# A change to a kernel

A Trainium2 kernel in raw Bass. Each change is traced through the code before it is run; then its result is given, and at the end why.

## The inputs

From the reference program:

~~~python
D_MODEL = 2048
BATCH = 1
SEQ = 256
DEPTH = 1
CHUNK = 64
RET_WIDTH = D_MODEL // 2
RET_HEADS = 8
RET_HEAD_DIM = RET_WIDTH // RET_HEADS
SSM_WIDTH = D_MODEL - RET_WIDTH
SSM_GROUP = 16
SSM_GROUPS = SSM_WIDTH // SSM_GROUP
SSM_STATE = 64
D_FF = -(-8 * D_MODEL // (3 * 256)) * 256
IN_WIDTH = 4 * RET_WIDTH + SSM_WIDTH
ROPE_BASE = 10000.0
EPS = 1e-6
kernel_name = "hybrid_retention_s5_block"
_drawn_inputs = setup_inputs
def setup_inputs(seed: int = 0) -> dict:
    key = jax.random.key(seed)
    ks = jax.random.split(key, 24)
    f32 = jnp.float32
    L = DEPTH
    def nrm(k, shape, scale):
        return jax.random.normal(k, shape, f32) * scale
    def gain(k, shape):
        return 1.0 + 0.02 * jax.random.normal(k, shape, f32)
    n = jnp.arange(SSM_STATE, dtype=f32)
    return {
        "x": nrm(ks[0], (BATCH, SEQ, D_MODEL), 1.0),
        "norm_mix_g": gain(ks[1], (L, D_MODEL)),
        "w_in": nrm(ks[2], (L, D_MODEL, IN_WIDTH), D_MODEL ** -0.5),
        "ret_gn_g": gain(ks[3], (L, RET_WIDTH)),
        "ssm_a_re": -0.5 + 0.01 * nrm(ks[4], (L, SSM_GROUPS, SSM_STATE), 1.0),
        "ssm_a_im": math.pi * n + 0.01 * nrm(ks[5], (L, SSM_GROUPS, SSM_STATE), 1.0),
        "ssm_log_dt": jax.random.uniform(ks[6], (L, SSM_GROUPS), f32, math.log(1e-3), math.log(1e-1)),
        "ssm_b_re": nrm(ks[7], (L, SSM_GROUPS, SSM_STATE, SSM_GROUP), (2 * SSM_GROUP) ** -0.5),
        "ssm_b_im": nrm(ks[8], (L, SSM_GROUPS, SSM_STATE, SSM_GROUP), (2 * SSM_GROUP) ** -0.5),
        "ssm_c_re": nrm(ks[9], (L, SSM_GROUPS, SSM_GROUP, SSM_STATE), (2 * SSM_STATE) ** -0.5),
        "ssm_c_im": nrm(ks[10], (L, SSM_GROUPS, SSM_GROUP, SSM_STATE), (2 * SSM_STATE) ** -0.5),
        "ssm_d": nrm(ks[11], (L, SSM_WIDTH), 1.0),
        "ssm_w_glu": nrm(ks[12], (L, SSM_WIDTH, SSM_WIDTH), SSM_WIDTH ** -0.5),
        "ssm_b_glu": nrm(ks[13], (L, SSM_WIDTH), 0.01),
        "ssm_out_g": gain(ks[14], (L, SSM_WIDTH)),
        "w_out": nrm(ks[15], (L, D_MODEL, D_MODEL), D_MODEL ** -0.5),
        "norm_ffn_g": gain(ks[16], (L, D_MODEL)),
        "w_gate": nrm(ks[17], (L, D_MODEL, D_FF), D_MODEL ** -0.5),
        "w_up": nrm(ks[18], (L, D_MODEL, D_FF), D_MODEL ** -0.5),
        "w_down": nrm(ks[19], (L, D_FF, D_MODEL), D_FF ** -0.5),
        "norm_final_g": gain(ks[20], (D_MODEL,)),
    }
def setup_inputs(seed=0):
    import zlib
    import numpy as np
    out = dict(_drawn_inputs(seed))
    spreads = {}
    factors = {'norm_mix_g': 2.801,
     'ret_gn_g': 54.652,
     'ssm_a_re': 200.0,
     'ssm_b_glu': 45.616,
     'ssm_out_g': 100.96,
     'norm_ffn_g': 18.974,
     'norm_final_g': 23.685,
     'ssm_a_im': 44.008,
     'ssm_log_dt': 45.848,
     'ssm_b_re': 61.48,
     'ssm_b_im': 60.192,
     'ssm_c_re': 60.696,
     'ssm_c_im': 61.384}
    for name, (base, spread) in spreads.items():
        noise = np.random.default_rng([zlib.crc32(name.encode()), seed]).standard_normal(out[name].shape)
        drawn = base * np.exp(spread * noise) if base else spread * noise
        out[name] = __import__('jax').numpy.asarray(drawn.astype(out[name].dtype))
    for name, factor in factors.items():
        out[name] = (out[name] * factor).astype(out[name].dtype)
    return out
~~~

## The kernel

This version passes the check below. Parts that the changes do not touch are left out, as marked.

~~~python
from contextlib import ExitStack
import numpy as np
import concourse.bass as bass
from concourse import mybir
P = 128
D_MODEL = 2048
SEQ = 256
TOK = SEQ // P
CHUNK = 64
HEADS = 8
HEAD_DIM = 128
RET_W = D_MODEL // 2
GROUPS, STATE, CH = 64, 64, 16
D_FF = -(-8 * D_MODEL // (3 * 256)) * 256
IN_W = 5 * RET_W
KB = D_MODEL // P
NCOL = 512
EPS = 1e-6
LOC, NCH = 8, 32
KPAD = 2 * LOC - 1
RAW = 4
SPL = 4
CK = 2 * NCOL
GRP = KB // 2
IN_COLS = [8, 9, 4, 5, 0, 2, 1, 3, 6, 7]
N_IN = len(IN_COLS) * GRP
N_GLU = 8
N_OUT = 16
GLU0 = N_IN
RET0 = GLU0 + N_GLU
SSM0 = RET0 + N_OUT
FFN0 = SSM0 + N_OUT
FG = D_FF // NCOL
LOOP0 = FFN0 + 2 * GRP
TURN = 3 * GRP
TAIL0 = LOOP0 + TURN * (FG - 1)
# ... lines 37 to 40 left out
V_MIX, V_FFN, V_BGLU, V_OUTG, V_RETG, V_SGN, V_TURN, V_COUNT = 0, 16, 32, 40, 48, 56, 58, 59
N_VEC = V_COUNT + 32
BG = 8
NB = GROUPS // BG
# ... lines 45 to 50 left out
U_TR = (12, 19)
WB_AT = (13, 15, 18, 20, 22, 24, 26, 28)
TR_AT = (15, 17, 21, 23, 25, 27, 29, 31)
V_AT = (21, 23, 25, 27, 29, 31, 33, 35)
LAST_V_AT = V_AT[-1] + 2
# ... lines 56 to 62 left out
K_AT = (33, 38, 40, 44, 49, 52, 57, 62)
Y_AT = (43, 47, 49, 53, 57, 65, 67, 71)
# ... lines 65 to 76 left out
Y1T_MM = (70, 72, 74, 76)
Y1T_OUT = (74, 76, 78, 80)
Y1T_AT = (79, 84)
GLU_ORDER = ((0, 0), (1, 0), (0, 1), (1, 1), (2, 0), (2, 1), (3, 0), (3, 1))
GLU_END = (3, 4, 6, 8)
# ... lines 82 to 87 stand in the diff
        return ctx.enter_context(nc.sbuf_tensor(name, shape, dt))
    def overlay(*layers):
        made, size = {}, 0
        for layer in layers:
            with ExitStack() as scope:
                for name, shape, dt in layer:
                    made[name] = scope.enter_context(nc.sbuf_tensor(name, shape, dt))
                size = max(size, sum(4 * int(np.prod(s[1:])) for _, s, _ in layer))
        sb("room_" + layers[0][0][0], [P, size // 4])
        return made
    def sem(name):
        return ctx.enter_context(nc.semaphore(name))
    with ctx:
        raw = sb("raw", [P, RAW, CK])
        w_hi = sb("w_hi", [P, SPL, CK], F32R)
        w_lo = sb("w_lo", [P, SPL, CK], F32R)
# ... lines 104 to 114 left out
        x2, state, swapped, kT, warm = (m[k] for k in ("x2", "state", "swapped", "kT", "warm"))
# ... lines 116 to 119 left out
        m = overlay([("u_loc", [P, GROUPS, NCH], F32)],
                    [("ffE_hi", [P, 4, SEQ], F32R), ("ffE_lo", [P, 4, SEQ], F32R)])
        u_loc, ffE_hi, ffE_lo = (m[k] for k in ("u_loc", "ffE_hi", "ffE_lo"))
        m = overlay(
            [("v", [P, TOK, RET_W], F32), ("sg", [P, TOK, RET_W], F32)],
            [("below_uT", [P, TOK, RET_W], F32), ("uT", [P, 8, SEQ], F32)],
            [("below_cosB", [P, TOK, RET_W], F32), ("cosB", [P, HALF, NCH], F32), ("sinB", [P, HALF, NCH], F32)],
            [("below_y1", [P, TOK, RET_W], F32), ("y1", [P, 2, LOC, HB, 2, CH], F32)],
            [("x_tok", [P, TOK, D_MODEL], F32)],
            [("g_final", [P, D_MODEL], F32)],
        )
# ... lines 131 to 146 stand in the diff
             ("wb0", [P, BG, LOC, CH], F32), ("below_wb1", [P, P], F32),
             ("wb1", [P, BG, LOC, CH], F32), ("wb2", [P, BG, LOC, CH], F32)],
            [("xT", [P, KB, SEQ], F32)],
            [("y1B_hi", [P, 4, SEQ], F32R), ("y1B_lo", [P, 4, SEQ], F32R), ("between", [P, 8, SEQ], F32),
             ("y1A_hi", [P, 4, SEQ], F32R), ("y1A_lo", [P, 4, SEQ], F32R)],
            [("h2B_hi", [P, 8, SEQ], F32R), ("h2B_lo", [P, 8, SEQ], F32R)],
        )
        y1A_hi, y1A_lo, y1B_hi, y1B_lo, cl, k_tab, decays, wb_t, xT, h2B_hi, h2B_lo = (
            m[k] for k in ("y1A_hi", "y1A_lo", "y1B_hi", "y1B_lo", "cl", "k_tab", "decays", "wb_t", "xT",
# ... lines 156 to 161 stand in the diff
            [("dec", [P, 2, TOK, SEQ], F32), ("sT", [P, 2, TOK, SEQ], F32)],
        )
        wbT, dec, sT = (m[k] for k in ("wbT", "dec", "sT"))
        cl_slots = [cl[:, i] for i in range(CBUF)] + [m["cl_extra"][:]]
        cl_t = sb("cl_t", [P, BG, LOC + 1, CH])
        kst = sb("kst", [P, 2, 2, KPAD * CH])
        vec = sb("vec", [P, N_VEC])
        ident = sb("ident", [P, P])
        ones = sb("ones", [P, 1])
        par = sb("par", [P, 3, GROUPS])
        dsk = sb("dsk", [P, GROUPS // 4])
# ... lines 173 to 180 left out
        ss4 = sb("ss4", [P, 2, 4, TOK])
        rstd = sb("rstd", [P, 5, TOK])
# ... lines 183 to 186 left out
        ps = ctx.enter_context(nc.psum_tensor("ps", [P, 8, NCOL], F32))
        R_MIX, R_SSM, R_FFN, R_FIN = range(4)
# ... lines 189 to 200 left out
        d_vec, d_par, d_rope, d_dsk, d_ident, d_xres, d_gfin, d_out = (sem(n) for n in (
            "d_vec", "d_par", "d_rope", "d_dsk", "d_ident", "d_xres", "d_gfin", "d_out"))
        names = (
            "high_done low_done pe_done xh_ready xl_ready proj_free dve_step pool_step angles_ready turn_step decays_ready scanned state_ready "
            "const_ready warm_ready table_ready c_ready ss_ready rstd_mix_ready rstd_ssm_ready rstd_ffn_ready rstd_fin_ready dt_ready trig_in_ready "
# ... lines 206 to 212 stand in the diff
        block = ctx.enter_context(nc.Block())
        def in_col(n):
            return IN_COLS[n // GRP]
        def chunk_source(n):
# ... lines 217 to 219 left out
            elif n < RET0:
                pair, half_ = GLU_ORDER[n - GLU0]
                return A["ssm_w_glu"][4 * P * half_:4 * P * (half_ + 1), SEQ * pair:SEQ * (pair + 1)
# ... lines 223 to 254 left out
        def _(sp):
            def load(n, src, turn=None):
                slot = n % RAW
                if turn is not None:
                    sp.wait_ge(S["low_done"], turn * TURN + (n - RAW + 1))
                elif n >= RAW:
                    sp.wait_ge(S["low_done"], n - RAW + 1)
                glu = turn is None and GLU0 <= n < RET0
                sp.dma_start((raw4 if glu else raw2)[:, slot], src).then_inc(d_raw[slot], 16)
            def load_decay(h):
                if h < 2:
                    sp.wait_ge(S["y_mm"], 3)
                else:
                    sp.wait_ge(S["sT_ready"], h - 1)
                sp.dma_start(dec[:, h % 2], A["decay"][h]).then_inc(d_dec[h % 2], 16)
            def before(n):
                if n < KB // 2:
                    sp.dma_start(xT[:, 2 * n:2 * n + 2], A["xT"][:, 2 * n:2 * n + 2]).then_inc(d_xT[n], 16)
                for t in range(TOK):
                    if n == 6 + 2 * t:
                        sp.dma_start(x_tok[:, t], A["x_tok"][:, t]).then_inc(d_xtok[t], 16)
                if n == 9:
                    sp.dma_start(ident[:], A["ident"]).then_inc(d_ident, 16)
                if n == 10:
                    sp.dma_start(b_re[:, 0:GROUPS], A["bc"][:, 0]).then_inc(d_b, 16)
                    sp.dma_start(b_im[:], A["bc"][:, 1]).then_inc(d_b, 16)
                if n == 13:
                    sp.dma_start(c_tab[:], A["bc"][:, 2:4]).then_inc(d_c, 16)
# ... lines 283 to 289 stand in the diff
                    if n == DECAY_LOAD[h]:
                        load_decay(h)
                if n == GLU0 + 9:
                    sp.wait_ge(S["y1T_mm"], 4)
                    sp.wait_ge(S["score_mm"], HEADS)
                    sp.dma_start(x2[:], A["x_tok"]).then_inc(d_xres, 16)
# ... lines 296 to 298 left out
            sp.wait_ge(S["ret_ready"], 2)
            sp.dma_start(g_final[:], A["g_final"]).then_inc(d_gfin, 16)
            with sp.Fori(0, FG - 1) as j:
                for c in range(TURN):
                    if c < 2 * GRP:
                        w = A["w_gate"] if c < GRP else A["w_up"]
                        k = 2 * (c % GRP)
                        src = w[k * P:(k + 2) * P, bass.ds((j + 1) * NCOL, NCOL)]
                    else:
                        col, k = divmod(c - 2 * GRP, 2)
                        src = A["w_down"][bass.ds(j * (4 * P) + 2 * k * P, 2 * P), col * NCOL:(col + 1) * NCOL]
                    load(LOOP0 + c, src.rearrange("(b p) n -> p b n", p=P), turn=j)
            for c in range(GRP):
                col, k = divmod(c, 2)
# ... lines 313 to 324 stand in the diff
                if turn is None:
                    act.wait_ge(d_raw[n % RAW], 16 * (n // RAW + 1))
                    if n >= SPL:
                        act.wait_ge(S["pe_done"], n - SPL + 1)
                    s = n
                else:
                    s = at
                    act.wait_ge(d_raw[s % RAW], turn * (16 * TURN // RAW) + 16 * (s // RAW + 1))
                    act.wait_ge(S["pe_done"], turn * TURN + (s - SPL + 1))
                nc.scalar.activation(w_hi[:, s % SPL], raw[:, s % RAW], ACT.Copy).then_inc(S["high_done"], 1)
# ... lines 335 to 344 left out
            nc.scalar.activation(half[:, 0:1], warm[:, 0:1], ACT.Copy).then_inc(S["table_ready"], 1)
            def ret_out(p):
                act.wait_ge(S["head_mm"], 2 * p + 2)
                nc.scalar.activation(ret[:, 2 * p:2 * p + 2].rearrange("p h s -> p (h s)"), ps[:, 7],
                                     ACT.Copy).then_inc(S["out_free"], 1)
            def turn_table(h, step):
# ... lines 351 to 354 left out
                else:
# ... lines 356 to 360 left out
                    else:
                        act.wait_ge(S["const_ready"], 1)
# ... lines 363 to 371 left out
            def side(n):
                gi, r = divmod(n - 4 - (GRP - 1), GRP)
                if n in (9, 10):
# ... lines 375 to 378 left out
                    nc.scalar.activation(ps[:, 4:8], x_tok[:, t].rearrange("p (a b) -> p a b", a=4), ACT.Square,
                                         accum_out=ss[:, R_MIX, t:t + 1]).then_inc(S["ss_ready"], 1)
                if n == 16:
                    act.wait_ge(d_c, 16)
                    for x, scale in ((0, vec[:, V_SGN + 1:V_SGN + 2]), (1, -1.0)):
                        c_flat = c_tab[:, x].rearrange("p g c -> p (g c)")
                        nc.scalar.activation(c_flat, c_flat, ACT.Copy, scale=scale).then_inc(S["c_ready"], 1)
                if n == 8:
                    act.wait_ge(S["trig_in_ready"], 1)
                    nc.scalar.activation(scr[:, 6], scr[:, 4], ACT.Sin).then_inc(S["trig_ready"], 1)
                    nc.scalar.activation(scr[:, 7], scr[:, 4], ACT.Sin, scale=0.5).then_inc(S["trig_ready"], 1)
                evac = (n - 4 - (GRP - 1)) // GRP if r == 0 and n != SG_DUE - 5 else 8 if n == SG_DUE else -1
                if 0 <= evac < len(IN_COLS):
# ... lines 392 to 396 left out
                    for t in range(TOK):
                        src = ps[:, 2 * (gi % 2) + t]
                        scale = rstd[:, R_MIX, t:t + 1]
                        half_ = (c % 2) * NCOL
# ... lines 401 to 406 left out
                        else:
                            dst, func = qs[:, t], ACT.Copy
                            if gi == 4 and t == 0:
                                act.wait_ge(S["wb_ready"], NB)
# ... lines 411 to 414 left out
                        nc.scalar.activation(dst, src, func, scale=scale).then_inc(S["proj_free"], 1)
                for h in range(2):
                    if n == U_TR[h] + 4:
                        act.wait_ge(S["uT_mm"], h + 1)
                        nc.scalar.activation(uT[:, 4 * h:4 * h + 4].rearrange("p (a b) s -> p a (b s)", a=2),
                                             ps[:, 4:6], ACT.Copy).then_inc(S["u_copied"], 1)
# ... lines 421 to 484 left out
                for h in range(2):
                    if n == Y1T_AT[h]:
                        act.wait_ge(S["y1T_ready"], 2 * h + 2)
                        act.wait_ge(S["y_mm"], NB)
# ... lines 489 to 501 left out
            def y1T_out(r):
                h, part = divmod(r, 2)
                act.wait_ge(S["y1T_mm"], r + 1)
                if r == 0:
                    act.wait_ge(S["cl_ready"], NB)
# ... lines 507 to 516 left out
            def glu_half(q):
                act.wait_ge(S["zT_ready"], q + 1)
                nc.scalar.activation(sqT[:, 4 * q:4 * q + 4], zT[:, 4 * q:4 * q + 4], ACT.Square
                                     ).then_inc(S["sqT_ready"], 1)
                for c in range(4):
                    c8 = 4 * q + c
                    nc.scalar.activation(actB_hi[:, c8], zT[:, c8], ACT.Copy,
                                         scale=vec[:, V_OUTG + c8:V_OUTG + c8 + 1]).then_inc(S["ssm_hi"], 1)
            def ret_high(q):
                for p in (2 * q, 2 * q + 1):
                    act.wait_ge(S["retT_mm"], p + 1)
                    for h in range(2):
                        nc.scalar.activation(actA_hi[:, 2 * p + h], ps[:, 4 + p, SEQ * h:SEQ * (h + 1)], ACT.Copy,
                                             scale=vec[:, V_RETG + 2 * p + h:V_RETG + 2 * p + h + 1]
                                             ).then_inc(S["ret_hi"], 1)
            def h2_high(c):
                act.wait_ge(S["h2_mm"], c + 1)
                for k in range(4):
                    kb = 4 * c + k
                    src = ps[:, 4 + 2 * (c % 2) + k // 2, SEQ * (k % 2):SEQ * (k % 2 + 1)]
                    nc.scalar.activation(h2(kb, 0), src, ACT.Copy, scale=vec[:, V_FFN + kb:V_FFN + kb + 1]
                                         ).then_inc(S["h2_hi"], 1)
            def x2_square(c):
                act.wait_ge(S["cols_added"], 5 + c)
                for t in range(TOK):
                    if c or t:
                        act.wait_ge(S["x2_sq"], 2 * c + t)
                    nc.scalar.activation(sqT[:, 0:2].rearrange("p a s -> p (a s)"),
                                         x2[:, t, NCOL * c:NCOL * (c + 1)], ACT.Square,
                                         accum_out=ss4[:, 0, c, t:t + 1]).then_inc(S["x2_sq"], 1)
# ... lines 547 to 555 left out
            def silu(chunks):
                act.wait_ge(S["pe_done"], chunks)
                for t in range(TOK):
                    nc.scalar.activation(ff_act[:, t], ps[:, t], ACT.Silu, scale=rstd[:, R_FFN, t:t + 1]
                                         ).then_inc(S["silu_ready"], 1)
# ... lines 561 to 568 left out
            def turn(j, last=False):
                for c in range(SPL, TURN + SPL):
                    high(None, turn=j, at=LOOP0 + c)
                    if c == GRP + SPL - 1:
                        ffT_high(j + 1)
                        silu(j * TURN + (LOOP0 + GRP))
                    if last and c == 2 * GRP + 8:
                        act.wait_ge(S["ffT_mm"], FG)
                        nc.scalar.activation(ffE_hi[:].rearrange("p (a b) s -> p a (b s)", a=2), ps[:, 0:2], ACT.Copy
                                             ).then_inc(S["ffT_hi_ready"], 1)
            with act.Fori(0, FG - 2) as j:
                turn(j)
# ... lines 581 to 600 stand in the diff
            def link(ins):
                steps[0] += 1
                ins.then_inc(S["dve_step"], 1)
                dve.wait_ge(S["dve_step"], steps[0])
            tt, ts, stt = nc.vector.tensor_tensor, nc.vector.tensor_scalar, nc.vector.scalar_tensor_tensor
            def low(n, turn=None, at=None):
                if turn is None:
                    dve.wait_ge(S["high_done"], n + 1)
                    s = n
                else:
                    s = at
                    dve.wait_ge(S["high_done"], turn * TURN + (s + 1))
                tt(w_lo[:, s % SPL], raw[:, s % RAW], w_hi[:, s % SPL].bitcast(F32), ALU.subtract
                   ).then_inc(S["low_done"], 1)
# ... lines 615 to 631 left out
            def angles():
# ... lines 633 to 640 left out
                ts(scr[:, 4], scr[:, 10], -3.1415925, 3.1415925, ALU.max, ALU.min).then_inc(S["trig_in_ready"], 1)
# ... lines 642 to 676 left out
            def s5_powers(done):
# ... lines 678 to 691 left out
                nc.vector.memset(b_re[:, GROUPS], 0.0).then_inc(S["b_pad_ready"], 1)
# ... lines 693 to 812 left out
            def y1_low(q):
                dve.wait_ge(S["y1T_hi_ready"], q + 1)
                hi, lo = y1T_parts[q]
                tt(lo[:], y1T[:, 4 * q:4 * q + 4], hi[:].bitcast(F32), ALU.subtract).then_inc(S["y1T_lo_ready"], 1)
            def glu_half(q):
                dve.wait_ge(S["sig_ready"], 4 * q + 4)
                at = slice(4 * q, 4 * q + 4)
                tt(zT[:, at], zT[:, at], y1T[:, at], ALU.mult).then_inc(S["zT_ready"], 1)
                dve.wait_ge(S["ssm_hi"], 4 * q + 4)
                dve.wait_ge(S["zT_ready"], q + 1)
                for c in range(4 * q, 4 * q + 4):
                    gain_low(actB_lo[:, c], zT[:, c], V_OUTG + c, actB_hi[:, c]).then_inc(S["ssm_lo"], 1)
            def ret_low(q):
                for p in (2 * q, 2 * q + 1):
                    dve.wait_ge(S["ret_hi"], 2 * p + 2)
                    for h in range(2):
                        gain_low(actA_lo[:, 2 * p + h], ps[:, 4 + p, SEQ * h:SEQ * (h + 1)], V_RETG + 2 * p + h,
                                 actA_hi[:, 2 * p + h]).then_inc(S["ret_lo"], 1)
            def h2_low(c):
                for k in range(4):
                    kb = 4 * c + k
                    if k % 2 == 0:
                        dve.wait_ge(S["h2_hi"], kb + 2)
                    src = ps[:, 4 + 2 * (c % 2) + k // 2, SEQ * (k % 2):SEQ * (k % 2 + 1)]
                    gain_low(h2(kb, 1), src, V_FFN + kb, h2(kb, 0)).then_inc(S["h2_lo"], 1)
            def out_col_ret(c):
                if c == 0:
                    dve.wait_ge(d_xres, 16)
                dve.wait_ge(S["pe_done"], RET0 + 4 * (c + 1))
                cols = x2[:, :, NCOL * c:NCOL * (c + 1)]
                b0 = 2 * (c % 2)
                tt(cols, ps[:, b0:b0 + 2], cols, ALU.add).then_inc(S["cols_added"], 1)
            def out_col_ssm(c):
# ... lines 846 to 848 left out
                dve.wait_ge(S["cols_added"], c + 1)
# ... lines 850 to 852 left out
                last.then_inc(S["cols_added"], 1)
            def ff(count, chunks):
                dve.wait_ge(S["pe_done"], chunks)
                dve.wait_ge(S["silu_ready"], count * 2)
                for t in range(TOK):
                    last = stt(ff_act[:, t], ps[:, 2 + t], rstd[:, R_FFN, t:t + 1], ff_act[:, t], ALU.mult, ALU.mult)
                last.then_inc(S["ff_ready"], 1)
# ... lines 860 to 864 left out
            def down_col(chunks, before, c):
                dve.wait_ge(S["pe_done"], chunks)
                dve.wait_ge(S["cols_added"], before)
                b0 = 6 - 2 * (c % 2)
                cols = x2[:, :, NCOL * c:NCOL * (c + 1)]
                tt(cols, ps[:, b0:b0 + 2], cols, ALU.add).then_inc(S["cols_added"], 1)
            def side(n):
# ... lines 872 to 890 left out
                for b in range(NB):
# ... lines 892 to 895 left out
                    if n == K_AT[b] + 4:
                        dve.wait_ge(S["kpsum_free"], b + 1)
                        diag = kst_w[:, b % 2, :, LOC - 1]
                        tt(diag, diag, dtmp[:, 2 * b:2 * b + 2], ALU.add).then_inc(S["kst_ready"], 1)
# ... lines 900 to 908 left out
                for q in range(2):
                    if n == Y1T_AT[q]:
                        y1_low(q)
                    if n == NORM_AT[q]:
                        normalise(q)
                    if n == GLU0 + GLU_END[2 * q + 1] + 3:
# ... lines 915 to 921 stand in the diff
                if r == 0 and 0 <= c < 4:
                    out_col_ret(c)
                if r == 0 and 4 <= c < 8:
                    out_col_ssm(c - 4)
                c, r = divmod(n - (SSM0 + 9), 4)
# ... lines 927 to 930 left out
            for n in range(LOOP0 + SPL):
# ... lines 932 to 939 left out
            def turn(j, last=False):
                for c in range(SPL, TURN + SPL):
# ... lines 942 to 946 left out
                    if last and c == 2 * GRP + 8:
                        dve.wait_ge(S["ffT_hi_ready"], FG)
                        tt(ffE_lo[:].rearrange("p (a b) s -> p a (b s)", a=2), ps[:, 0:2],
                           ffE_hi[:].rearrange("p (a b) s -> p a (b s)", a=2).bitcast(F32), ALU.subtract
                           ).then_inc(S["ffT_lo_ready"], 1)
                    if c >= 2 * GRP + 5 and c % 2:
                        col = (c - 2 * GRP - 5) // 2
                        down_col(j * TURN + (LOOP0 + 2 * GRP + 2 * col + 2), j * 4 + (col + 5), col)
# ... lines 955 to 992 stand in the diff
            def link(ins):
                steps[0] += 1
                ins.then_inc(S["pool_step"], 1)
                pool.wait_ge(S["pool_step"], steps[0])
            tt, ts = nc.gpsimd.tensor_tensor, nc.gpsimd.tensor_scalar
            def rsqrt(dst, src, ready, width=TOK):
                tt(dst, src, half[:, 0:width], ALU.pow).then_inc(ready, 1)
            pool.wait_ge(S["table_ready"], 1)
            nc.gpsimd.memset(half[:], -0.5)
            nc.gpsimd.memset(ones[:], 1.0)
            nc.gpsimd.memset(decays[:, :, 0], 0.0)
            nc.gpsimd.memset(kst_w[:, 0, :, 0:LOC - 1], 0.0)
            nc.gpsimd.memset(kst_w[:, 1, :, 0:LOC - 1], 0.0).then_inc(S["const_ready"], 1)
# ... lines 1006 to 1017 left out
            def u_local(h):
                pool.wait_ge(S["u_copied"], h + 1)
# ... lines 1020 to 1035 left out
            def load_k(b):
                pool.wait_ge(d_kst[b % 2], 16 * (b // 2 + 1))
                if b == 0:
                    pool.wait_ge(S["wb_mm"], NB)
# ... lines 1040 to 1058 left out
            for q in range(2):
                if q == 0:
                    for b in range(6, NB):
# ... lines 1062 to 1064 left out
                at = slice(8 * q, 8 * q + 8)
                link(ts(rv[:, at], mv[:, at, 1], 1.0, EPS, ALU.mult, ALU.add))
                rsqrt(rret[:, at], rv[:, at], S["rret_ready"], 8)
            pool.wait_ge(S["ssq_ready"], 1)
            rsqrt(rstd[:, R_SSM], ss[:, R_SSM], S["rstd_ssm_ready"])
            for c in range(1, 4):
                pool.wait_ge(S["x2_sq"], 2 * c + 2)
# ... lines 1072 to 1083 stand in the diff
        @block.tensor
        def _(pe):
            mm, tr = nc.tensor.matmul, nc.tensor.transpose
            def three(o, x_hi, x_lo, h, l, first, last):
                mm(o, x_hi, h, start=first, stop=False)
                mm(o, x_hi, l, start=False, stop=False)
                return mm(o, x_lo, h, start=False, stop=last)
            def column_chunk(n, s, blocks, banks, first, last):
                for k in range(2):
                    at = slice(NCOL * k, NCOL * (k + 1))
                    hi, lo = blocks[k]
                    for t in range(TOK):
                        tok = slice(P * t, P * (t + 1))
                        ins = three(ps[:, banks + t], hi[:, tok], lo[:, tok], w_hi[:, s, at], w_lo[:, s, at],
# ... lines 1098 to 1105 stand in the diff
                return [(act_block(kb + k, 0), act_block(kb + k, 1)) for k in range(2)]
            def h2_pair(kb):
                return [(h2(kb + k, 0), h2(kb + k, 1)) for k in range(2)]
            def ff_pair(hi, lo, kb):
                return [(hi[:, kb + k], lo[:, kb + k]) for k in range(2)]
            def u_transposes(h):
# ... lines 1112 to 1114 left out
                    pe.wait_ge(d_ident, 16)
                else:
                    pe.wait_ge(S["wbT_ready"], sum(t < U_TR[1] for t in TR_AT))
                for blk in range(4 * h, 4 * h + 4):
                    for t in range(TOK):
# ... lines 1120 to 1137 stand in the diff
                    pe.wait_ge(S["b_pad_ready"], 1)
                    pe.wait_ge(S["wbT_ready"], NB)
                else:
                    pe.wait_ge(S["kpsum_free"], b)
                if K_BANK[b] == 6:
                    pe.wait_ge(S["v_free"], 2 * NB)
                for g in range(BG):
                    h, q = divmod(g, 4)
                    gg = BG * b + g
                    ins = mm(ps[32 * q:32 * q + 32, K_BANK[b], P * h:P * (h + 1)],
# ... lines 1148 to 1150 left out
            def inputs_back(b):
                pe.wait_ge(S["vt_ready"], 2 * b + 2)
                if b:
                    pe.wait_ge(S["v_free"], 2 * b)
                for x in range(2):
                    for a in range(2):
                        ins = tr(ps[:, 6, P * (2 * x + a):P * (2 * x + a + 1)], vt[:, a, STATE * x:STATE * x + P],
                                 ident[:])
                ins.then_inc(S["vT_mm"], 1)
            def chunk_inputs(b):
                pe.wait_ge(S["wbT_ready"], b + 1)
                if b % HB == 0:
                    pe.wait_ge(d_u[b // HB], 16 * LOC)
# ... lines 1164 to 1207 left out
            def y_batch(b):
                pe.wait_ge(S["state_ready"], b // HB + 1)
                pe.wait_ge(d_ktab[b % TBUF], 16 * LOC * (b // TBUF + 1))
                if b:
                    pe.wait_ge(S["y1_ready"], b)
                else:
                    pe.wait_ge(S["vt_ready"], 2 * NB)
                if Y_BANK[b] == 6:
                    pe.wait_ge(S["kpsum_free"], NB)
# ... lines 1217 to 1226 left out
            def y1_transposes(r):
                h, part = divmod(r, 2)
# ... lines 1229 to 1237 left out
            def ret_transposes(q):
# ... lines 1239 to 1243 left out
                    pe.wait_ge(S["sT_ready"], 8)
                for p in (2 * q, 2 * q + 1):
                    for h in range(2):
                        for t in range(TOK):
# ... lines 1248 to 1263 stand in the diff
                    pe.wait_ge(S["h2_lo"], 4 * (c - 1))
                elif c == 0:
                    pe.wait_ge(S["ssq_ready"], 1)
                for k in range(4):
                    for t in range(TOK):
                        at = (k % 2) * SEQ + t * P
                        col = P * (4 * c + k)
                        ins = tr(ps[:, 4 + 2 * (c % 2) + k // 2, at:at + P], x2[:, t, col:col + P], ident[:])
                ins.then_inc(S["h2_mm"], 1)
            def ff_transposes(count, bank=4):
                pe.wait_ge(S["ff_ready"], count)
                for k in range(4):
                    for t in range(TOK):
# ... lines 1277 to 1297 stand in the diff
                for i in range(4):
                    if n == QK_TR[i]:
                        qk_transposes(i)
                for h in range(HEADS):
                    if n == HEAD_AT[h]:
                        head(h)
                    if n == SCORE_AT[h]:
                        score(h)
                for r in range(4):
                    if n == Y1T_MM[r]:
                        y1_transposes(r)
                for q in range(2):
                    if n == RET_TR[q]:
                        ret_transposes(q)
                c, r = divmod(n - (SSM0 + 5), 4)
                if r == 0 and 0 <= c < 4:
                    h2_transposes(c)
# ... lines 1315 to 1326 left out
            for n in range(GLU0, RET0):
                pair, half_ = GLU_ORDER[n - GLU0]
# ... lines 1329 to 1333 left out
                pe.wait_ge(S["y1T_lo_ready"], 1 + half_)
# ... lines 1335 to 1346 left out
            for n in range(RET0, FFN0):
                idx, i = divmod(n - RET0, 4)
                c, part = idx % 4, idx // 4
                if i == 0 and idx >= 2:
                    pe.wait_ge(S["cols_added"], idx - 1)
                if part == 0 and i == 0 and c < 2:
                    pe.wait_ge(S["sig_ready"], 6 + 2 * c)
                if part == 0 and c == 0:
                    pe.wait_ge(S["ret_lo"], 2 * i + 2)
                if part == 1 and c == 0 and i == 0:
                    pe.wait_ge(S["ssm_lo"], 8)
# ... lines 1358 to 1360 left out
            for n in range(FFN0, LOOP0):
                up, i = divmod(n - FFN0, GRP)
                if n == FFN0:
                    pe.wait_ge(S["cols_added"], 7)
                if n == FFN0 + GRP:
                    pe.wait_ge(S["cols_added"], 8)
                if not up and i % 2 == 0:
                    pe.wait_ge(S["h2_lo"], 2 * i + 4)
# ... lines 1369 to 1371 left out
            def turn(j, final=False):
                for c in range(TURN):
                    part, i = divmod(c, GRP)
                    if c == 0:
                        pe.wait_ge(S["silu_ready"], (j + 1) * 2)
                    if c == GRP:
                        pe.wait_ge(S["ff_ready"], j + 1)
# ... lines 1379 to 1383 left out
                    else:
                        col, k = divmod(i, 2)
                        if k == 0 and col >= 2:
                            pe.wait_ge(S["cols_added"], j * 4 + (7 + col))
                        column_chunk(None, c % SPL, ff_pair(ffT_hi, ffT_lo, 2 * k), 6 - 2 * (col % 2), k == 0, k == 1)
                    if final and c == 2 * GRP + 4:
                        ff_transposes(FG, 0)
                    if c == GRP - 1:
                        pe.wait_ge(S["cols_added"], j * 4 + 8)
                        ff_transposes(j + 1)
# ... lines 1394 to 1417 stand in the diff
    return (LOC * np.arange(NCH)[None, :] + np.arange(LOC)[:, None]).reshape(-1)
def _constants():
    time = _time_order()
    f32 = np.float32
# ... lines 1422 to 1479 left out
~~~

## The check

Each version is built for the chip and then run in the instruction-level simulator with its race detector on. The run must end, and the outputs must be finite and agree with the reference within bounds. A version can fail by a data race, a semaphore race, a deadlock, NaN or inf, wrong values, a read of memory that it has not written, or a refusal by the build. The simulator fills memory that was never written with NaN and refuses most reads of bytes that still belong to an earlier tile.

## Change 1, to the kernel above

~~~diff
--- before.py
+++ after.py
@@ -82,6 +82,11 @@
 SIDE_FIRST = (GLU0 + 3, GLU0 + 4)
 SIDE_FIRST_LOW = (GLU0 + 4,)
 WARM = 4
+SQUARES_AT = 8
+LAST_ORDER = ((0, 0), (0, 1), (1, 0), (1, 1), (2, 0), (3, 0), (2, 1), (3, 1))
+LAST_BANK = {2: 6, 3: 0}
+OUT_PARTS = ((0, slice(0, 1024)), (0, slice(1024, 2048)),
+             (1, slice(0, 512)), (1, slice(512, 1024)), (1, slice(1024, 1536)))
 def build(nc, A, out):
     ctx = ExitStack()
     def sb(name, shape, dt=F32):
@@ -131,16 +136,6 @@
         v, sg, uT, x_tok, g_final = (m[k] for k in ("v", "sg", "uT", "x_tok", "g_final"))
         cos, sin, y1 = (cosA, m["cosB"]), (sinA, m["sinB"]), m["y1"]
         m = overlay(
-            [("b_im", [P, GROUPS, CH], F32), ("above_b_im", [P, 2, GROUPS, CH], F32), ("b_re", [P, GROUPS + 1, CH], F32),
-             ("c", [P, 2, GROUPS, CH], F32), ("pr", [P, LOC + 1, GROUPS], F32), ("pi", [P, LOC + 1, GROUPS], F32)],
-            [("qs", [P, TOK, NCOL], F32), ("qr", [P, TOK, NCOL], F32), ("rot", [P, TOK, NCOL], F32)],
-            [("zT", [P, 8, SEQ], F32), ("sqT", [P, 8, SEQ], F32), ("y1T", [P, 8, SEQ], F32)],
-            [("x_gain", [P, TOK, D_MODEL], F32)],
-        )
-        b_im, b_re, c_tab, pr, pi = (m[k] for k in ("b_im", "b_re", "c", "pr", "pi"))
-        qs, qr, rot, zT, sqT, y1T, x_gain = (m[k] for k in ("qs", "qr", "rot", "zT", "sqT", "y1T", "x_gain"))
-        sb("to_128", [P, 16])
-        m = overlay(
             [("cl", [P, CBUF, BG, LOC + 1, CH], F32), ("k_tab", [P, TBUF, BG, P], F32),
              ("decays", [P, HALF, NCH], F32)],
             [("below_wb_t", [P, BG, LOC + 1, CH], F32), ("wb_t", [P, BG, LOC, CH], F32), ("above_wb_t", [P, P], F32),
@@ -156,6 +151,16 @@
                            "h2B_hi", "h2B_lo"))
         wb = [m[k] for k in ("wb0", "wb1", "wb2")]
         y1T_parts = ((y1A_hi, y1A_lo), (y1B_hi, y1B_lo))
+        m = overlay(
+            [("b_im", [P, GROUPS, CH], F32), ("above_b_im", [P, 2, GROUPS, CH], F32), ("b_re", [P, GROUPS + 1, CH], F32),
+             ("c", [P, 2, GROUPS, CH], F32), ("pr", [P, LOC + 1, GROUPS], F32), ("pi", [P, LOC + 1, GROUPS], F32)],
+            [("qs", [P, TOK, NCOL], F32), ("qr", [P, TOK, NCOL], F32), ("rot", [P, TOK, NCOL], F32)],
+            [("zT", [P, 8, SEQ], F32), ("sqT", [P, 8, SEQ], F32), ("y1T", [P, 8, SEQ], F32)],
+            [("x_gain", [P, TOK, D_MODEL], F32)],
+        )
+        b_im, b_re, c_tab, pr, pi = (m[k] for k in ("b_im", "b_re", "c", "pr", "pi"))
+        qs, qr, rot, zT, sqT, y1T, x_gain = (m[k] for k in ("qs", "qr", "rot", "zT", "sqT", "y1T", "x_gain"))
+        sb("to_128", [P, 16])
         m = overlay(
             [("wbT", [P, 2, BG, P], F32)],
             [("cl_extra", [P, BG, LOC + 1, CH], F32)],
@@ -206,7 +211,7 @@
             "trig_ready pow_ready uT_mm u_copied cl_ready wb_ready wb0_ready wb_mm k_mm wbT_ready "
             "kpsum_free kst_ready r8_ready b_pad_ready v_mm v_free qr_ready qk_mm qk_free score_mm sT_ready head_mm out_free "
             "bn_ready rret_ready ret_ready retT_mm ret_hi ret_lo y_mm y1_ready zero_ready vt_ready vT_mm y1T_mm y1T_ready y1T_hi_ready y1T_lo_ready sig_ready "
-            "zT_ready sqT_ready ssm_hi ssm_lo ssq_mm ssq_ready cols_added last_added h2_mm h2_hi h2_lo x2_sq silu_ready ff_ready "
+            "zT_ready sqT_ready ssm_hi ssm_lo sq_added ssq_mm ssq_ready cols_added last_added h2_mm h2_hi h2_lo x2_sq silu_ready ff_ready "
             "ffT_mm ffT_hi_ready ffT_lo_ready fin_sq gain_done fin_ready fin1_ready last_mm"
         ).split()
         S = {n: sem(n) for n in names}
@@ -283,7 +288,7 @@
                 if n == 14:
                     sp.dma_start(dsk[:], A["dsk"]).then_inc(d_dsk, 16)
                     sp.dma_start(eye16[:], A["eye16"]).then_inc(d_dsk, 16)
-                if n == LAST_V_AT + 4:
+                if n == LAST_V_AT + 6:
                     sp.wait_ge(S["vT_mm"], NB)
                     sp.dma_start(rope[:], A["rope"]).then_inc(d_rope, 16)
                 for h in range(HEADS):
@@ -313,12 +318,10 @@
                 row = (FG - 1) * 4 * P + 2 * k * P
                 load(TAIL0 + c, A["w_down"][row:row + 2 * P, col * NCOL:(col + 1) * NCOL]
                      .rearrange("(b p) n -> p b n", p=P))
-            for i in range(3):
-                t, h = divmod(i, 2)
+            for i, (t, at) in enumerate(OUT_PARTS):
                 sp.wait_ge(S["fin_ready"], i + 1)
-                sp.dma_start(out[:, t, 1024 * h:1024 * (h + 1)], x_gain[:, t, 1024 * h:1024 * (h + 1)]
-                             ).then_inc(d_out, 16)
-            sp.wait_ge(d_out, 64)
+                sp.dma_start(out[:, t, at], x_gain[:, t, at]).then_inc(d_out, 16)
+            sp.wait_ge(d_out, 16 * (len(OUT_PARTS) + 1))
         @block.scalar
         def _(act):
             def high(n, turn=None, at=None):
@@ -581,20 +584,20 @@
             turn(FG - 2, last=True)
             for c in range(SPL, GRP):
                 high(TAIL0 + c)
-            for c in range(4):
-                for t in range(TOK):
-                    act.wait_ge(S["last_added"], 2 * c + t + 1)
-                    if c or t:
-                        act.wait_ge(S["fin_sq"], 2 * c + t)
-                    nc.scalar.activation(y1T[:, 0:2].rearrange("p a s -> p (a s)"),
-                                         x2[:, t, NCOL * c:NCOL * (c + 1)], ACT.Square,
-                                         accum_out=ss4[:, 1, c, t:t + 1]).then_inc(S["fin_sq"], 1)
-            act.wait_ge(S["gain_done"], 5)
+            for i, (c, t) in enumerate(LAST_ORDER):
+                act.wait_ge(S["last_added"], i + 1)
+                if i:
+                    act.wait_ge(S["fin_sq"], i)
+                nc.scalar.activation(y1T[:, 0:2].rearrange("p a s -> p (a s)"),
+                                     x2[:, t, NCOL * c:NCOL * (c + 1)], ACT.Square,
+                                     accum_out=ss4[:, 1, c, t:t + 1]).then_inc(S["fin_sq"], 1)
+            act.wait_ge(S["gain_done"], 6)
             act.wait_ge(S["rstd_fin_ready"], 2)
-            nc.scalar.activation(x_gain[:, 1, 1024:2048], x_gain[:, 1, 1024:2048], ACT.Copy, scale=rstd[:, R_FIN, 1:2]
+            at = slice(NCOL * 3, NCOL * 4)
+            nc.scalar.activation(x_gain[:, 1, at], x_gain[:, 1, at], ACT.Copy, scale=rstd[:, R_FIN, 1:2]
                                  ).then_inc(S["fin1_ready"], 1)
             act.wait_ge(S["fin1_ready"], 1)
-            act.dma_start(out[:, 1, 1024:2048], x_gain[:, 1, 1024:2048]).then_inc(d_out, 16)
+            act.dma_start(out[:, 1, at], x_gain[:, 1, at]).then_inc(d_out, 16)
         @block.vector
         def _(dve):
             steps = [0]
@@ -915,7 +918,13 @@
                         glu_half(q)
                     if n == RET_TR[q] + 4:
                         ret_low(q)
-                if n == RET0 + 10:
+                if n == RET0 + SQUARES_AT:
+                    dve.wait_ge(S["sqT_ready"], 2)
+                    for k in (4, 2):
+                        if k < 4:
+                            dve.wait_ge(S["sq_added"], 1)
+                        tt(sqT[:, 0:k], sqT[:, 0:k], sqT[:, k:2 * k], ALU.add).then_inc(S["sq_added"], 1)
+                if n == RET0 + SQUARES_AT + 5:
                     dve.wait_ge(S["ssq_mm"], 1)
                     ts(ss[:, R_SSM], ps[:, 4, 0:TOK], 1 / RET_W, EPS, ALU.mult, ALU.add).then_inc(S["ssq_ready"], 1)
                 c, r = divmod(n - (RET0 + 7), 4)
@@ -955,38 +964,49 @@
             with dve.Fori(0, FG - 2) as j:
                 turn(j)
             turn(FG - 2, last=True)
-            def finish_col(col):
+            def add_col(col):
                 at = slice(NCOL * col, NCOL * (col + 1))
                 dve.wait_ge(S["pe_done"], TAIL0 + 2 * col + 2)
                 dve.wait_ge(S["cols_added"], 4 * (FG - 1) + col + 5)
                 for t in range(TOK):
                     tt(x2[:, t, at], ps[:, 6 - 2 * (col % 2) + t], x2[:, t, at], ALU.add
                        ).then_inc(S["last_added"], 1)
+            def gain_col(col):
+                at = slice(NCOL * col, NCOL * (col + 1))
                 dve.wait_ge(S["last_added"], 2 * col + 2)
                 tt(x_gain[:, :, at], x2[:, :, at], g_final[:, at].unsqueeze(1).to_broadcast([P, TOK, NCOL]),
                    ALU.mult).then_inc(S["gain_done"], 1)
+            def finish_part(i):
+                col, t = LAST_ORDER[i]
+                at = slice(NCOL * col, NCOL * (col + 1))
+                dve.wait_ge(S["last_mm"], i - 3)
+                if i == 4:
+                    dve.wait_ge(S["cols_added"], 4 * FG + 4)
+                tt(x2[:, t, at], ps[:, LAST_BANK[col] + t], x2[:, t, at], ALU.add).then_inc(S["last_added"], 1)
+                dve.wait_ge(S["last_added"], i + 1)
+                tt(x_gain[:, t, at], x2[:, t, at], g_final[:, at], ALU.mult).then_inc(S["gain_done"], 1)
+            def scale_parts(which):
+                dve.wait_ge(S["gain_done"], 4 + 2 * which)
+                dve.wait_ge(S["rstd_fin_ready"], which + 1)
+                for t, at in OUT_PARTS:
+                    if t == which:
+                        ts(x_gain[:, t, at], x_gain[:, t, at], rstd[:, R_FIN, t:t + 1], None, ALU.mult
+                           ).then_inc(S["fin_ready"], 1)
             dve.wait_ge(d_gfin, 16)
-            for c in range(SPL, GRP):
-                low(TAIL0 + c)
-                if c % 2:
-                    finish_col((c - 5) // 2)
-            finish_col(2)
-            at = slice(NCOL * 3, NCOL * 4)
-            for t in range(TOK):
-                dve.wait_ge(S["last_mm"], t + 1)
-                if t == 0:
-                    dve.wait_ge(S["cols_added"], 4 * FG + 4)
-                tt(x2[:, t, at], ps[:, 4 + t], x2[:, t, at], ALU.add).then_inc(S["last_added"], 1)
-                dve.wait_ge(S["last_added"], 7 + t)
-                tt(x_gain[:, t, at], x2[:, t, at], g_final[:, at], ALU.mult).then_inc(S["gain_done"], 1)
-            for i in range(3):
-                t, h = divmod(i, 2)
-                at = slice(1024 * h, 1024 * (h + 1))
-                if h == 0:
-                    dve.wait_ge(S["gain_done"], 4 + t)
-                    dve.wait_ge(S["rstd_fin_ready"], t + 1)
-                ts(x_gain[:, t, at], x_gain[:, t, at], rstd[:, R_FIN, t:t + 1], None, ALU.mult
-                   ).then_inc(S["fin_ready"], 1)
+            low(TAIL0 + 4)
+            low(TAIL0 + 5)
+            add_col(0)
+            gain_col(0)
+            low(TAIL0 + 6)
+            add_col(1)
+            low(TAIL0 + 7)
+            gain_col(1)
+            finish_part(4)
+            finish_part(5)
+            scale_parts(0)
+            finish_part(6)
+            finish_part(7)
+            scale_parts(1)
         @block.gpsimd
         def _(pool):
             steps = [0]
@@ -1072,12 +1092,13 @@
                 link(tt(ss4[:, 0, 0], ss4[:, 0, 0], ss4[:, 0, c], ALU.add))
             link(ts(ss[:, R_FFN], ss4[:, 0, 0], 1 / D_MODEL, EPS, ALU.mult, ALU.add))
             rsqrt(rstd[:, R_FFN], ss[:, R_FFN], S["rstd_ffn_ready"])
-            for c in range(1, 3):
-                pool.wait_ge(S["fin_sq"], 2 * c + 2)
-                link(tt(ss4[:, 1, 0], ss4[:, 1, 0], ss4[:, 1, c], ALU.add))
+            pool.wait_ge(S["fin_sq"], 4)
+            link(tt(ss4[:, 1, 0], ss4[:, 1, 0], ss4[:, 1, 1], ALU.add))
             for t in range(TOK):
-                pool.wait_ge(S["fin_sq"], 7 + t)
                 one = slice(t, t + 1)
+                pool.wait_ge(S["fin_sq"], 5 + 2 * t)
+                link(tt(ss4[:, 1, 0, one], ss4[:, 1, 0, one], ss4[:, 1, 2, one], ALU.add))
+                pool.wait_ge(S["fin_sq"], 6 + 2 * t)
                 link(tt(ss[:, R_FIN, one], ss4[:, 1, 0, one], ss4[:, 1, 3, one], ALU.add))
                 link(ts(ss[:, R_FIN, one], ss[:, R_FIN, one], 1 / D_MODEL, EPS, ALU.mult, ALU.add))
                 rsqrt(rstd[:, R_FIN, one], ss[:, R_FIN, one], S["rstd_fin_ready"], 1)
@@ -1098,8 +1119,6 @@
                                     first and k == 0, last and k == 1)
                         if 2 * k + t == 3:
                             ins.then_inc(S["pe_done"], 1)
-                        if n is not None:
-                            beside(n, 2 * k + t)
             def ready(n, turn=None):
                 pe.wait_ge(S["low_done"], n + 1 if turn is None else turn * TURN + (n + 1))
             def act_pair(kb):
@@ -1120,18 +1139,17 @@
                         at = (blk % 2) * SEQ + t * P
                         ins = tr(ps[:, 4 + blk // 2 % 2, at:at + P], u_tok[:, t, P * blk:P * (blk + 1)], ident[:])
                 ins.then_inc(S["uT_mm"], 1)
-            def wb_transposes(b, part):
-                if part == 1:
-                    pe.wait_ge(S["wb_ready"], b + 1)
-                    pe.wait_ge(S["wb0_ready"], b + 1)
-                    pe.wait_ge(S["u_copied"], 1 if TR_AT[b] < U_TR[1] else 2)
-                    if b:
-                        pe.wait_ge(S["wbT_ready"], b)
-                for g in range(4 * (part - 1), 4 * part):
+            def wb_transposes(b):
+                pe.wait_ge(S["wb_ready"], b + 1)
+                pe.wait_ge(S["wb0_ready"], b + 1)
+                if b:
+                    pe.wait_ge(S["wbT_ready"], b)
+                else:
+                    pe.wait_ge(S["u_copied"], 1)
+                for g in range(BG):
                     ins = tr(ps[:, 4 + g // 4, P * (g % 4):P * (g % 4 + 1)],
                              wb[b % 3][:, g].rearrange("p d c -> p (d c)"), ident[:])
-                if part == 2:
-                    ins.then_inc(S["wb_mm"], 1)
+                ins.then_inc(S["wb_mm"], 1)
             def k_tables(b):
                 pe.wait_ge(S["cl_ready"], b + 1)
                 if b == 0:
@@ -1248,16 +1266,14 @@
                             at = SEQ * h + P * t
                             ins = tr(ps[:, 4 + p, at:at + P], ret[:, 2 * p + h, P * t:P * (t + 1)], ident[:])
                     ins.then_inc(S["retT_mm"], 1)
-            def channel_squares(part):
-                if part == 0:
-                    pe.wait_ge(S["const_ready"], 1)
-                    pe.wait_ge(S["sqT_ready"], 2)
-                    pe.wait_ge(S["ret_lo"], 4)
-                t, half_ = divmod(part, 2)
-                for k in range(4 * half_, 4 * half_ + 4):
-                    ins = mm(ps[:, 4, t:t + 1], sqT[:, k, P * t:P * (t + 1)], ones[:], start=(k == 0), stop=(k == 7))
-                if part == 3:
-                    ins.then_inc(S["ssq_mm"], 1)
+            def channel_squares():
+                pe.wait_ge(S["const_ready"], 1)
+                pe.wait_ge(S["sq_added"], 2)
+                pe.wait_ge(S["ret_lo"], 4)
+                for t in range(TOK):
+                    for k in range(2):
+                        ins = mm(ps[:, 4, t:t + 1], sqT[:, k, P * t:P * (t + 1)], ones[:], start=(k == 0), stop=(k == 1))
+                ins.then_inc(S["ssq_mm"], 1)
             def h2_transposes(c):
                 pe.wait_ge(S["cols_added"], 5 + c)
                 if c >= 2:
@@ -1277,21 +1293,21 @@
                         at = (k % 2) * SEQ + t * P
                         ins = tr(ps[:, bank + k // 2, at:at + P], ff_act[:, t, P * k:P * (k + 1)], ident[:])
                 ins.then_inc(S["ffT_mm"], 1)
-            def beside(n, part):
+            def side(n):
                 for b in range(NB):
-                    if n == TR_AT[b] and part in (1, 2):
-                        wb_transposes(b, part)
-                    if n == V_AT[b] and part == 0:
+                    if n == V_AT[b]:
                         chunk_inputs(b)
-                    if n == K_AT[b] and part == 0:
+                if n == LAST_V_AT:
+                    inputs_back(NB - 1)
+                for b in range(NB):
+                    if n == TR_AT[b]:
+                        wb_transposes(b)
+                    if n == K_AT[b]:
                         k_tables(b)
-                    if n == Y_AT[b] and part == 0:
+                    if n == Y_AT[b]:
                         y_batch(b)
-                if n == LAST_V_AT and part == 0:
-                    inputs_back(NB - 1)
-                if n == RET0 + 6:
-                    channel_squares(part)
-            def side(n):
+                if n == RET0 + SQUARES_AT:
+                    channel_squares()
                 for h in range(2):
                     if n == U_TR[h]:
                         u_transposes(h)
@@ -1394,24 +1410,25 @@
             with pe.Fori(0, FG - 2) as j:
                 turn(j)
             turn(FG - 2, final=True)
-            for i in range(GRP - 2):
+            for i in range(GRP // 2):
                 col, k = divmod(i, 2)
-                if k == 0 and col >= 2:
-                    pe.wait_ge(S["last_added"], 2 * (col - 1))
-                elif k == 0:
+                if k == 0:
                     pe.wait_ge(S["cols_added"], 4 * (FG - 1) + 7 + col)
                 if i == 0:
                     pe.wait_ge(S["ffT_lo_ready"], FG)
                 ready(TAIL0 + i)
                 column_chunk(None, i % SPL, ff_pair(ffE_hi, ffE_lo, 2 * k), 6 - 2 * (col % 2), k == 0, k == 1)
-            pe.wait_ge(S["last_added"], 4)
-            ready(TAIL0 + GRP - 1)
-            for t in range(TOK):
+            for i, (col, t) in enumerate(LAST_ORDER[4:]):
                 tok = slice(P * t, P * (t + 1))
+                if i == 0:
+                    pe.wait_ge(S["last_added"], 2)
                 for k in range(4):
-                    s, at = (GRP - 2 + k // 2) % SPL, slice(NCOL * (k % 2), NCOL * (k % 2 + 1))
-                    ins = three(ps[:, 4 + t], ffE_hi[:, k, tok], ffE_lo[:, k, tok], w_hi[:, s, at], w_lo[:, s, at],
-                                k == 0, k == 3)
+                    n = TAIL0 + 2 * col + k // 2
+                    if t == 0 and k % 2 == 0:
+                        ready(n)
+                    at = slice(NCOL * (k % 2), NCOL * (k % 2 + 1))
+                    ins = three(ps[:, LAST_BANK[col] + t], ffE_hi[:, k, tok], ffE_lo[:, k, tok],
+                                w_hi[:, n % SPL, at], w_lo[:, n % SPL, at], k == 0, k == 3)
                 ins.then_inc(S["last_mm"], 1)
 SSM_ORDER = np.arange(RET_W).reshape(2, 8, 4, CH).transpose(0, 2, 1, 3).reshape(-1)
 def _time_order():
~~~

### Trace

**Step 1. The hunks, in order.**
- Constants: SQUARES_AT, LAST_ORDER, LAST_BANK, OUT_PARTS are new.
- The b_im/qs/zT/x_gain overlay and to_128 move below the cl/wb overlay.
- Semaphore sq_added is added.
- The rope load moves from LAST_V_AT+4 to +6.
- SP stores five parts; the d_out total becomes 96.
- ACT: final squares follow LAST_ORDER, and the last scale covers one 512 column.
- DVE: sqT is folded 8 to 4 to 2 blocks; ssq moves to RET0+13; the tail is rewritten.
- Pool: the final sums are split by token block.
- PE: `beside` is deleted and its calls move into `side`; `wb_transposes` is no longer split and its waits change; `channel_squares` has two blocks per token; the tail uses LAST_BANK.

**Step 2. The overlay move.** Is a name taken from the wrong `m`? `wb` and `y1T_parts` are bound before the moved `m = overlay(`, and `cl_slots` uses `m["cl_extra"]` from the overlay after it. Layer one is 4096+8192+4160+8192+2304+2304 = 29248 bytes, and to_128 adds 64, as before. The total does not grow. Nothing printed reaches from one room into another.

**Step 3. Rope load.** At n=43, SP waits vT_mm 8 before load(43). `inputs_back(7)` stands at PE n=37. ACT and DVE may reach n=42 before needing load 43, two more than before. Group 4 (q) is evacuated at n=11+32=43, after load 43, and the rope DMA is issued in before(43). The d_rope waits are in left-out lines; nothing printed makes a cycle.

**Step 4. Squares.** Who fills sqT? ACT `glu_half(1)` issues the Square, then the four ssm_hi copies. DVE `glu_half(1)` at RET0+11-8 = RET0+3 already waits ssm_hi 8, so sqT_ready 2 cannot block at RET0+8. The fold adds blocks 4..7 onto 0..3, waits sq_added 1, then adds 2..3 onto 0..1. PE waits sq_added 2 and sums k=0,1 with start at 0 and stop at 1: all eight blocks are counted once. Bank 4 last held retT of p=0, closed by `ret_lo` 4. DVE low(RET0+8) needs pe_done RET0+5, which PE reaches before it stops in side(RET0+8). ssq at RET0+13 comes before out_col_ssm at RET0+23. No cycle.

**Step 5. PE tail.** FG=11, TAIL0=376, so slot 0 holds TAIL0. Four column_chunks raise pe_done to 380; high(383) needs 380, so ACT proceeds. Col 0 uses banks 6,7 after cols_added 47; col 1 uses 4,5 after 48. Part (2,0) writes bank 6 after last_added 2, by which time both col 0 adds have read 6 and 7. Part (3,0) writes bank 0, where the ffE transposes stood; PE already waited `ffT_lo_ready` FG, and DVE's low pass follows ACT's high pass. Part (2,1) uses 7, (3,1) uses 1. Chunks n=380..383 use slots 0..3; each `ready(n)` happens at t=0, before the t=1 parts.

**Step 6. DVE, ACT and Pool tail.** last_added: 2 after add_col(0), 4 after add_col(1), then 5..8. This matches LAST_ORDER[0..3]=(0,0),(0,1),(1,0),(1,1). finish_part(4) waits last_mm 1 and finish_part(7) waits 4, in PE's order. gain_done is 4 after part 5, with all of t=0 written; it is 6 at the end. Pool: fin_sq 4 covers cols 0 and 1; for t=0 it waits 5 and 6, for t=1 7 and 8, matching (2,0),(3,0),(2,1),(3,1). scale_parts(0) needs rstd 1, which needs fin_sq 6, which needs last_added 6, issued earlier by DVE. No cycle. DVE scales t=1 columns 0..1535 and ACT 1536..2047. The square scratch y1T starts at byte 16384 of its room, where x_gain ends. Five SP stores and one ACT store make 96.

**Step 7. `beside` into `side`: order.** At n=21, chunk_inputs(0) precedes wb_transposes(2), as before. At n=49 and 57 the loop over b keeps Y before K. A PE wait now stands at a chunk edge instead of inside the chunk, so pe_done is no further behind. Whether qk and head work falls at an equal n depends on left-out constants.

**Step 8. `wb_transposes`: the dropped wait.** Old: `pe.wait_ge(S["u_copied"], 1 if TR_AT[b] < U_TR[1] else 2)`. New: u_copied 1 only for b=0. TR_AT=(15,17,21,...) and U_TR=(12,19).
- b=0 at 15: u_copied 1, then write banks 4,5.
- b=1 at 17: wbT_ready 1.
- PE n=19: u_transposes(1) waits wbT_ready 2, then writes channel half 1 into `ps[:, 4 + blk // 2 % 2, ...]`, again banks 4 and 5.
- b=2 at 21: waits wb_ready 3, wb0_ready 3, wbT_ready 2, then writes `ps[:, 4 + g // 4, ...]`, banks 4 and 5.

Who reads half 1? ACT at n=23: `act.wait_ge(S["uT_mm"], h + 1)` and a Copy of `ps[:, 4:6]`, raising u_copied to 2. Does anything hold b=2 until that read ends?

wbT_ready 2 was met before u_transposes(1) even began, so it orders nothing here. Chunk 21 needs only low_done 22, hence high(21), which ACT issues before its n=23 work. chunk_inputs(0) waits d_u[0], the first half, fed by u_copied 1; d_u[1] comes only at b=4 if HB is four. PE's earlier waits are no later.

What remains is wb_ready 3 and wb0_ready 3. Their producers are in left-out lines; they build the wb operand (WB_AT[2]=18), and no printed line ties that operand to the second u copy. The removed wait was the printed guard for exactly this pair.

**Step 9. How it would show.** PE's transpose writes and ACT's reads meet in the same banks and quadrants. The Trainium skill's PSUM page says the hardware does not arbitrate between two engines on one bank and quadrant, and that colliding reads return wrong data. In time they are near: ACT at 23 needs pe_done 20, while PE goes on to chunks 20 and 21. For b=3 onward, wbT_ready 3 does not mend the earlier overwrite.

**Step 10. Weighing.** The tail, the fold, the stores and the overlay move close on their lines. The one open place is wb_transposes(2) after u_transposes(1), in banks 4 and 5. An unseen order through wb_ready or wb0_ready could still save it, but the printed lines give none. The forecast is a data race in PSUM between PE and ACT, met before any wrong value is compared.

Verdict before the run: it fails with a data race (chance of passing: 27 in 100).

### Result

The version failed with a data race.

~~~text
PsumBankConflict: PSUM bank conflict (core 0): PE WRITE(ps) and the earlier Activation READ(ps) both use PSUM bank 4, partitions 0-31, and nothing orders them: the earlier instruction is Activation instruction #62 and engine PE is only synchronized with Activation instructions through #58.
Prior Instruction I-693 : ACT Activation wait:S[uT_mm]>=2 out=[dt.float32@uT_set+1024:[[2048, 128], [1, 1024]]] in=[dt.float32@ps_set+2048:[[4096, 128], [1, 1024]], 0, 1, 0] func=ActivationFunctionType.Copy  update:S[u_copied]++1
Current Instruction I-3193 :  PE Matmult wait:S[wbT_ready]>=2 out=[dt.float32@ps_set+2048:[[4096, 128], [1, 128]]] in=[dt.float32@ident_set:[[128, 128], [1, 128]], dt.float32@wb2_set:[[1024, 128], [1, 128]]] start_tensor_calc=True stop_tensor_calc=True is_transpose=True tile_size=(128, 128) tile_position=(0, 0) 
~~~

## Trying a fix

Step 8 found this fault: Activation #62 is the second u copy (`uT_mm` 2), PE's write from `wb2` is `wb_transposes(2)`, and bank 4 is the shared bank. The repair must make batches after U_TR[1] wait for `u_copied` 2, beside the first bank write.

~~~diff
--- before.py
+++ after.py
@@ -1145,6 +1145,5 @@
                 if b:
                     pe.wait_ge(S["wbT_ready"], b)
-                else:
-                    pe.wait_ge(S["u_copied"], 1)
+                pe.wait_ge(S["u_copied"], 1 if TR_AT[b] < U_TR[1] else 2)
                 for g in range(BG):
                     ins = tr(ps[:, 4 + g // 4, P * (g % 4):P * (g % 4 + 1)],
~~~

With `u_copied` 2, `wb_transposes(2)` starts only after ACT has read banks 4 and 5. The new risk is a deadlock: PE stops at n=21 with `pe_done` at least 21, while ACT's high(23) needs 20, so ACT should reach the copy. Less certain is a second fault hidden behind the first, in the new order of K and V at n=33, the fold or the tail; left-out lines keep some doubt. Chance of passing: 80 in 100.

The patched version passed the check.

The run confirms that the patched version passes with the rest of the change in place, though it was not run on a chip. The patch cures the fault: batch 2 now waits for the second `u_copied`. It gives up only the overlap of that batch with the copy, which the kernel before the change did not have either. A wait for `u_copied` 2 at b=2 alone, with the wait for 1 kept at b=0, should also do, since later batches follow it in PE's queue; that form was not run.

## Why change 1 failed

The rule: two engines' accesses to one PSUM bank and quadrant must be ordered; here a write had to come after another engine's earlier read. It comes from the simulator's message, and the Trainium skill's PSUM page agrees. Before the change, `1 if TR_AT[b] < U_TR[1] else 2` gave that order for each batch.

On a chip the hardware would not arbitrate: it raises `PSUM_COLLISION` where the accesses overlap, and an early write would also destroy channels not yet copied.

The trace in hindsight. Steps 8 and 9 decided it and hold. Step 8 rested on left-out lines for the producers of `wb_ready` and `wb0_ready`; the message settles that neither orders this pair. Step 7 left open whether qk and head work falls at an equal n, and step 3 left the `d_rope` waits open. Step 7 also missed that at n=33 `chunk_inputs(6)` now comes before `k_tables(0)`, where it came after it; only the try names that new order. The patched version keeps the other hunks of the change, so those doubts, the fold, the tail and the moved overlay close together for the simulator's check only; no run tested one of them alone.

To carry over. When a helper that uses shared PSUM banks is rewritten and a wait for another engine's access is dropped for some batches, check for each batch which access of another engine last used those banks, and whether a wait that remains can be met only after that access has ended.
